# A change to a kernel

A Trainium2 kernel in raw Bass. Each change is traced through the code before it is run; then its result is given, and at the end why.

## The inputs

From the reference program:

~~~python
D_MODEL = 1024
BATCH = 1
SEQ = 512
DEPTH = 2
DEC_BATCH = 8
DEC_SEQ = 1
PAST_LEN = 256
PAGE_SIZE = 128
N_PAGES = PAST_LEN // PAGE_SIZE
HEAD_DIM = 64
W_A = D_MODEL // 2
W_B = D_MODEL - W_A
H_A = W_A // HEAD_DIM
H_B = W_B // HEAD_DIM
H_IDX = 4
D_IDX = 64
TOPK_MAX = 256
D_FF = 4 * D_MODEL
ROPE_THETA = 10000.0
EPS = 1e-6
Q_BLOCK = 128
RET_CHUNK = 128
COL_SIZES = (W_A, W_A, W_A, H_IDX * D_IDX, D_IDX, H_IDX, W_B, W_B, W_B, W_B)
N_IN = sum(COL_SIZES)
kernel_name = "hymba_dsa_retention_decoder_step"
F32 = jnp.float32
_drawn_inputs = setup_inputs
def setup_inputs(seed: int = 0) -> dict:
    key = jax.random.key(seed)
    ks = jax.random.split(key, 20)
    used = DEC_BATCH * N_PAGES
    n_pool = used + max(1, used // 4)
    nrm = jax.random.normal
    def gain(k, shape):
        return 1.0 + 0.05 * nrm(k, shape, F32)
    page_table = jax.random.permutation(ks[0], n_pool)[:used].reshape(DEC_BATCH, N_PAGES).astype(jnp.int32)
    return {
        "x_prompt": nrm(ks[1], (BATCH, SEQ, D_MODEL), F32),
        "x_sample": nrm(ks[2], (DEC_BATCH, DEC_SEQ, D_MODEL), F32),
        "cache_k": nrm(ks[3], (DEPTH, n_pool, PAGE_SIZE, H_A, HEAD_DIM), F32),
        "cache_v": nrm(ks[4], (DEPTH, n_pool, PAGE_SIZE, H_A, HEAD_DIM), F32),
        "cache_kidx": nrm(ks[5], (DEPTH, n_pool, PAGE_SIZE, D_IDX), F32),
        "state_ret": nrm(ks[6], (DEPTH, DEC_BATCH, H_B, HEAD_DIM, HEAD_DIM), F32),
        "page_table": page_table,
        "w_in": nrm(ks[7], (DEPTH, D_MODEL, N_IN), F32) * D_MODEL ** -0.5,
        "w_out": nrm(ks[8], (DEPTH, D_MODEL, D_MODEL), F32) * D_MODEL ** -0.5,
        "g_ret": gain(ks[9], (DEPTH, W_B)),
        "g_mix_pre": gain(ks[10], (DEPTH, D_MODEL)),
        "g_mix_post": gain(ks[11], (DEPTH, D_MODEL)),
        "g_ffn_pre": gain(ks[12], (DEPTH, D_MODEL)),
        "g_ffn_post": gain(ks[13], (DEPTH, D_MODEL)),
        "w_up": nrm(ks[14], (DEPTH, D_MODEL, D_FF), F32) * D_MODEL ** -0.5,
        "w_down": nrm(ks[15], (DEPTH, D_FF, D_MODEL), F32) * D_FF ** -0.5,
    }
def setup_inputs(seed=0):
    import zlib
    import numpy as np
    out = dict(_drawn_inputs(seed))
    spreads = {}
    factors = {}
    for name, (base, spread) in spreads.items():
        noise = np.random.default_rng([zlib.crc32(name.encode()), seed]).standard_normal(out[name].shape)
        drawn = base * np.exp(spread * noise) if base else spread * noise
        out[name] = __import__('jax').numpy.asarray(drawn.astype(out[name].dtype))
    for name, factor in factors.items():
        out[name] = (out[name] * factor).astype(out[name].dtype)
    return out
~~~

## The kernel

This version passes the check below. Parts that the changes do not touch are left out, as marked.

~~~python
import numpy as np
import concourse.bass as bass
from concourse import mybir
from contextlib import ExitStack
F32 = mybir.dt.float32
I32 = mybir.dt.int32
ALU = mybir.AluOpType
ACT = mybir.ActivationFunctionType
AX_X = mybir.AxisListType.X
D = 1024
DEPTH = 2
SEQ = 512
NB = 8
PAGE = 128
NPAGES = 2
PAST = PAGE * NPAGES
L = PAST + 1
HD = 64
NH = 8
NI = 4
# ... lines 21 to 24 left out
HALVES = (slice(0, SEQ // 2), slice(SEQ // 2, TOK))
# ... lines 26 to 30 left out
W = 512
W_IDX = NI * HD + HD + NI
# ... lines 33 to 35 left out
SLOTS = 4
# ... lines 37 to 42 left out
BLOCKED = (4, 5, 6)
# ... lines 44 to 62 left out
def parts_of(c):
    return len(BLOCKS) if c in BLOCKED else TILES
def done_base(c):
    return sum(parts_of(m) for m in range(c))
def read_base(c):
    return sum(1 if m in BLOCKED else TILES for m in range(c))
# ... lines 69 to 73 left out
def block_cost(c, i):
    if c in BLOCKED:
        return 8 if BLOCKS[i] else 4
    return 16 if tile_order(c)[i] < NT else 4
def head_steps(c, i):
# ... lines 79 to 81 left out
    n = ATT_BLOCKS.index((c, i))
# ... lines 83 to 122 left out
def product_number(q, n):
    return PRODUCTS.index((q, n)) + 1
def product_last(q):
    return max(product_number(q, n) for n in ROLES)
def sum_number(q, n):
    return SUMS.index((q, n)) + 1
def bank_before(q, n):
    found, bank = None, BANKS[q][ROLES[n]]
    for a, b in PRODUCTS[0:PRODUCTS.index((q, n))]:
        if BANKS[a][ROLES[b]] == bank:
            found = a, ROLES[b]
    return None if found == (q, ROLES[n]) else found
def opens(n):
    return n in (1, 4, 5, 6)
def unit_of(q):
    kind, half, i = STAGES[q]
    u = U_FFN + 2 * half * U_UP
    return [u + i] if kind == "up" else [u + U_UP + 2 * i, u + U_UP + 2 * i + 1]
def quad(q, which):
    kind, half, i = STAGES[q]
    return {"11": (2 * i, 0), "12": (2 * i, 1), "21": (2 * i + 1, 0), "22": (2 * i + 1, 1)}[which]
def adds_up(q):
    return STAGES[q][0:2] == ("down", 1)
def down_ready(q, which):
    p = STAGES[q][2]
    if p < 2:
        return 4 * p + ("11", "22", "21", "12").index(which) + 1
    return 9 + ("11", "21", "22", "12").index(which) // 2 * 4 + {"11": 2 * p - 4, "21": 2 * p - 3, "22": p - 2, "12": p}[which]
PER_LAYER = dict(
# ... lines 152 to 158 stand in the diff
    ssc_read=1, sbias_ready=1, smx_ready=2, sp_ready=2, om_ready=2, att_read=32, p_ready=32, gate_ready=5,
    kbd_ready=4, attm_ready=8, sbd_ready=4, qtd_ready=3, o_read=5, gvar_ready=5, b_ready=5, sret_ready=1, sopart=1,
    rstd_ready=6, x_ready=32, hn_ready=16, ht_ready=16, u2_ready=24, u3_ready=24, c22_ready=24, c21_ready=24,
    c12_ready=24, ft_ready=64, c11_dve=4, dn_ready=16, knew_done=8, gain_ready=5, osq_ready=5,
    pads_ready=2, sq_used=54, s_ready=96, kidx_in=256, gains_in=32, state_in=16, out_ki=32, out_k=32, out_v=32,
    out_r=48, bounce=64, bounce_o=16, w_slot0=208, w_slot1=208, w_slot2=224, w_slot3=224, c_slot0=128, c_slot1=128,
    c_slot2=128, c_slot3=128)
def item_bank(n):
    return n % 2
def square_first(norm, h, k):
    return [s for s in SQUARES if s[0:2] == (norm, h)][0] == (norm, h, k)
def square_direct(norm, h, k):
    return (norm, h) == (4, 1) and k in (4, 6)
def squares_of(layer):
    return [s for s in SQUARES if s[0] < 5 or layer < DEPTH - 1]
def square_number(layer, norm, h, k):
    order = squares_of(layer)
    n = order.index((norm, h, k)) + 1
    return n, sum(1 for s in order[0:n] if not square_first(*s) and not square_direct(*s))
def counter():
    n = {}
    def up(sem):
        n[sem.num] = n.get(sem.num, 0) + 1
        return n[sem.num]
    return n, up
def build(nc, x, w_idx, w_all, gains, g_first, g_ret, cache_k, cache_v, cache_ki, state, pages, tab_cos, tab_sin,
# ... lines 185 to 187 left out
    with ctx:
# ... lines 189 to 193 left out
        wring = [sb(f"wring{i}", [P, UNIT]) for i in range(SLOTS)]
        BIG = 4 * TILES * W + 3 * 4 * SEQ
        FFT, SUM_AT, SUM_SET = (KD + FT) * TOK, BIG + 2368, 1024
        arena = sb("arena", [P, BIG + CSLOTS * 4 * L + 3 * W + 256 + 384 + 512])
# ... lines 198 to 244 left out
        cs1, cs2 = quarter(kbd_flat, 0), quarter(kbd_flat, 2 * W)
# ... lines 246 to 288 left out
        def sem(name):
            s = ctx.enter_context(nc.semaphore(name))
            if name in PER_LAYER:
                per_layer[s.num] = PER_LAYER[name]
            return s
# ... lines 294 to 305 left out
        last_upd = sem("last_upd")
        y_mm = sem("y_mm")
        y_read = sem("y_read")
        sq_ready = sem("sq_ready")
        sq_used = sem("sq_used")
        stat_mm = sem("stat_mm")
        std_ready = sem("std_ready")
        rstd_ready = sem("rstd_ready")
        tok_mm = sem("tok_mm")
        tok_std = sem("tok_std")
        rtok_ready = sem("rtok_ready")
        h_ready = sem("h_ready")
        proj_done = sem("proj_done")
        proj_read = sem("proj_read")
        proj_p1 = sem("proj_p1")
        proj_c11 = sem("proj_c11")
        proj_p5 = sem("proj_p5")
        proj_u2 = sem("proj_u2")
        proj_u3 = sem("proj_u3")
        proj_c22 = sem("proj_c22")
        proj_c12 = sem("proj_c12")
# ... lines 327 to 332 stand in the diff
        tr_read = sem("tr_read")
        ts_mm = sem("ts_mm")
        ts_read = sem("ts_read")
        dot_mm = sem("dot_mm")
        dot_read = sem("dot_read")
        comb_done = sem("comb_done")
        sdot_mm = sem("sdot_mm")
        srelu_done = sem("srelu_done")
        wx_ready = sem("wx_ready")
        wm_mm = sem("wm_mm")
        wm_ready = sem("wm_ready")
        ssc_mm = sem("ssc_mm")
        ssc_read = sem("ssc_read")
        sbias_ready = sem("sbias_ready")
        bias_ready = sem("bias_ready")
        knew_done = sem("knew_done")
        cache_used = sem("cache_used")
        smx_ready = sem("smx_ready")
        sp_exp = sem("sp_exp")
        sp_ready = sem("sp_ready")
        spt_mm = sem("spt_mm")
# ... lines 354 to 367 left out
        sig_ready = sem("sig_ready")
# ... lines 369 to 416 left out
        w_slot = [sem(f"w_slot{i}") for i in range(SLOTS)]
# ... lines 418 to 430 left out
        def block_read(c, i):
            if c in BLOCKED and BLOCKS[i]:
                taken = {1: proj_p1, 2: proj_c11, 6: proj_u2, 5: proj_p5, 7: proj_u3, 3: proj_c12, 4: proj_c21}[BLOCKS[i]]
                return taken, BLOCKED.index(c) + 1
            return proj_read, read_base(c) + (1 if c in BLOCKED else i + 1)
# ... lines 436 to 442 left out
        def chunk_block(c, which):
            a, b = int(which[0]) - 1, int(which[1]) - 1
            v = wring[(2 * c + b) % SLOTS][:].rearrange("p (k n) -> p k n", n=W)
            return v[:, :, a * 2 * P:(a + 1) * 2 * P]
        def tokens_of(c):
            return {4: zr[1], 5: zr[0], 6: gate}[c]
        def quad_of(c, which):
            a, b = int(which[0]) - 1, int(which[1]) - 1
            return tokens_of(c)[:, 2 * b:2 * b + 2, a * 2 * P:(a + 1) * 2 * P]
        def product_bank(c, n):
            return ps[:, bank_of(c, BLOCKS.index(n)), 0:W].rearrange("p (t n) -> p t n", t=2)
        def product_at(c, n):
            return done_base(c) + BLOCKS.index(n) + 1
        def past(s):
            return now[0] * per_layer.get(s.num, 0)
        def unit_used(u):
            if u < U_PROJ:
                return proj_done, done_base(u // 2 + 1)
# ... lines 461 to 476 left out
        def early_block(q, which):
            v = wring[(U_PROJ + U_OUT + q // 2) % SLOTS][:].rearrange("p (i b j n) -> p i b j n", i=2, b=2, n=P)
            return v[:, q % 2, int(which[1]) - 1]
        def block_at(q, which):
            units = unit_of(q)
            a, b = int(which[0]) - 1, int(which[1]) - 1
            if len(units) == 1:
                v = wring[units[0] % SLOTS][:].rearrange("p (a b j n) -> p a b j n", a=2, b=2, n=P)
                return v[:, a, b]
            return wring[units[a] % SLOTS][:].rearrange("p (j b n) -> p b j n", b=2, n=P)[:, b]
        @block.sync
        def _(sp):
# ... lines 489 to 497 left out
            for l in range(DEPTH):
# ... lines 499 to 501 left out
                def unit(u):
                    if u >= SLOTS:
                        sm, v = unit_used(u - SLOTS)
                        sp.wait_ge(sm, past(sm) + v)
                    elif l:
                        sp.wait_ge(st_mm, past(st_mm) - PER_LAYER["st_mm"] + unit_used(UNITS - SLOTS + u)[1])
                    if U_PROJ + U_OUT <= u < U_FFN:
                        first = U_PROJ + U_OUT + 2 * (u - U_PROJ - U_OUT) - 2
                        src = w_all[l:l + 1, first:first + 2, :, 0:UNIT // 2].rearrange("a b p n -> p (a b) n")
                        dst = wring[u % SLOTS][:].rearrange("p (i n) -> p i n", i=2)
                    else:
                        at = u - 2 if u < U_FFN else u - 2 - U_HALF
                        src, dst = w_all[l:l + 1, at:at + 1].rearrange("a b p n -> (a b p) n"), wring[u % SLOTS][:]
                    sp.dma_start(dst, src).then_inc(w_slot[u % SLOTS], 16)
                def cache_tile(i):
# ... lines 517 to 519 left out
                    for j in range(NPAGES):
                        pid = page[b * NPAGES + j]
                        if i < NB:
                            src = cache_k[l:l + 1, bass.ds(pid, 1)].rearrange("a b (h p) k -> p (a b h) k", p=P)
                            dst = c[:].rearrange("p (h k) -> p h k", k=L)[:, :, j * PAGE:(j + 1) * PAGE]
                        else:
                            src = cache_v[l:l + 1, bass.ds(pid, 1)].rearrange("a b k n -> (a b k) n")
                            dst = c[:, j * W:(j + 1) * W]
                        sp.dma_start(dst, src).then_inc(c_slot[i % CSLOTS], 16)
                if l:
                    for u in range(2):
                        sp.wait_ge(st_mm, past(st_mm) - PER_LAYER["st_mm"] + unit_used(UNITS - SLOTS + u)[1])
# ... lines 532 to 577 left out
        def _(pe):
            mm = nc.tensor.matmul
            counts, up = counter()
            def unit_here(u):
                if u < 2 and now[0]:
                    pe.wait_ge(next_w[u], 16 * now[0])
                if u >= 2:
                    pe.wait_ge(w_slot[u % SLOTS], past(w_slot[u % SLOTS]) + 16 * (u // SLOTS + (u % SLOTS >= 2)))
# ... lines 586 to 607 left out
            def first_chunk():
                for k in range(KD):
# ... lines 610 to 613 left out
                    for t in range(NT):
                        last = mm(ps[:, bank_of(0, t), 0:W_IDX], h_feat[:, k, token_cols(t)], wt, start=(k == 0), stop=(k == KD - 1))
                        if k == KD - 1:
                            last.then_inc(proj_done, 1)
# ... lines 618 to 621 left out
            def sample_tile(c, i, k):
                wt = wring[(2 * c + k // 4) % SLOTS]
# ... lines 624 to 628 left out
            def project(c, between):
                width = W if c else W_IDX
                for i, t in enumerate(tile_order(c)):
                    if c == 0 and now[0] == 0 and t < NT:
                        continue
                    if i == 0:
                        unit_here(2 * c)
                    if bank_taken(c, i):
                        taken, value = bank_taken(c, i)
                        pe.wait_ge(taken, past(taken) + value)
                    for k in range(KD):
                        if i == 0 and k == 4:
                            unit_here(2 * c + 1)
                        if c == 0 and now[0] and t in (0, SEQ // 2 // P):
                            pe.wait_ge(h_ready, past(h_ready) - 2 * KD + (KD if t else 0) + k + 1)
                        if t < NT:
                            wt = wring[(2 * c + k // 4) % SLOTS][:, (k % 4) * width:(k % 4 + 1) * width]
                            last = mm(ps[:, bank_of(c, i), 0:width], h_feat[:, k, token_cols(t)], wt,
                                      start=(k == 0), stop=(k == KD - 1))
                        else:
                            last = sample_tile(c, i, k)
                        if k < KD - 1:
# ... lines 651 to 656 stand in the diff
                    if i < 2:
                        unit_here(2 * c + i)
# ... lines 659 to 673 stand in the diff
                        t, j = divmod(k, 4)
                        low, high = slice(t * P, (t + 1) * P), slice((t + 2) * P, (t + 3) * P)
                        if n == 0:
                            last = sample_tile(c, i, k)
                        else:
                            a = {1: chunk_block(c, "11"), 2: chunk_block(c, "12"), 3: chunk_block(c, "12"),
                                 4: chunk_block(c, "22"), 5: cs1, 6: cs2, 7: chunk_block(c, "21")}[n][:, j, :]
                            b = {1: h_feat[:, j, low], 2: h_feat[:, 4 + j, low], 3: h_feat[:, 4 + j, high], 4: in4[:, j, low],
                                 5: (last_in1 if c == 6 else in1)[:, j, low], 6: in2[:, j, low], 7: in3[:, j, low]}[n]
                            last = mm(product_bank(c, n)[:, t, :], b, a, start=(opens(n) and k == 0), stop=(j == 3),
                                      skip_group_check=True)
                        if k < KD - 1:
                            between(i, k)
                    last.then_inc(proj_done, 1)
                    between(i, KD - 1)
            def transpose_group(z, c0, c1):
                g = counts.get(tr_mm.num, 0) - past(tr_mm)
                if g >= 2:
                    pe.wait_ge(tr_read, past(tr_read) + g - 1)
                for t in range(NT):
                    last = nc.tensor.transpose(ps[0:c1 - c0, 4 + g % 2, t * P:(t + 1) * P], z[:, t, c0:c1], idn[:])
                last.then_inc(tr_mm, 1)
# ... lines 696 to 712 left out
            def beside_q(i, k):
# ... lines 714 to 721 left out
                if 1 <= i <= 3 and k % 4 == 1:
                    j = 4 * (i - 1) + k // 2
                    b, h = 1 + j // NI, j % NI
                    if j == 0:
                        pe.wait_ge(tr_read, past(tr_read) + 3)
                    else:
                        pe.wait_ge(dot_read, past(dot_read) + j)
# ... lines 729 to 732 left out
                if (i, k) == (3, KD - 1):
                    pe.wait_ge(kidx_in, past(kidx_in) + 16 * NB * NPAGES)
                    pe.wait_ge(ts_read, past(ts_read) + 1)
# ... lines 736 to 739 left out
            def beside_k(i, k):
# ... lines 741 to 745 left out
                if (i, k) == (0, KD - 1):
                    pe.wait_ge(wm_ready, past(wm_ready) + 1)
                    pe.wait_ge(srelu_done, past(srelu_done) + 1)
# ... lines 749 to 751 left out
                if (i, k) == (1, KD - 1):
                    pe.wait_ge(rope_done, past(rope_done) + 2 * TILES)
                    pe.wait_ge(dot_read, past(dot_read) + 3 * NI)
# ... lines 755 to 759 left out
            def beside_v(i, k):
                if (i, k) == (1, KD - 1):
                    pe.wait_ge(rope_done, past(rope_done) + 3 * TILES)
                    pe.wait_ge(ts_read, past(ts_read) + 2)
# ... lines 764 to 785 left out
            def attend(i):
# ... lines 787 to 801 left out
                if i < NT * NH and i % 2 == 0:
                    b, h = divmod(i, NH)
                    if i == 0:
                        pe.wait_ge(tr_read, past(tr_read) + 11)
# ... lines 806 to 825 left out
            def beside_qb(i, k):
                if (i, k) == (0, 3):
                    sample_scores(1)
                if (i, k) == (1, 5):
                    pe.wait_ge(ssc_read, past(ssc_read) + 1)
                    pe.wait_ge(ts_read, past(ts_read) + 3)
# ... lines 832 to 910 left out
            def beside_vb(i, k):
# ... lines 912 to 918 left out
                if (i, k) == (1, 5):
                    pe.wait_ge(tr_read, past(tr_read) + 19)
# ... lines 921 to 930 left out
            def item(n):
# ... lines 932 to 935 left out
                for k in range(KD):
                    last = mm(ps[:, item_bank(n), 0:span(h)], wring[u % SLOTS][:, (m % 2 * KD + k) * P:(m % 2 * KD + k + 1) * P],
# ... lines 938 to 1050 left out
        def _(act):
# ... lines 1052 to 1068 left out
            for dst, src in loads:
                act.dma_start(dst, src).then_inc(const_in, 16)
            act.wait_ge(zeroed, 1)
            act.wait_ge(first_h, KD)
            def square(norm, h, k, src):
                number, added = square_number(now[0], norm, h, k)
                if square_first(norm, h, k):
                    if norm > 2:
                        act.wait_ge(stat_mm, past(stat_mm) + {(3, 0): 1, (3, 1): 3, (4, 0): 2, (4, 1): 4, (5, 0): 5, (5, 1): 6}[norm, h])
                    dst = ssum[:, HALVES[h]]
                elif square_direct(norm, h, k):
                    dst = direct_square(k)
                else:
                    if added >= 3:
                        act.wait_ge(sq_used, past(sq_used) + added - 2)
                    dst = sqr[added % 2][:, 0:span(h)]
                nc.scalar.activation(dst, src, ACT.Square).then_inc(sq_ready, 1)
# ... lines 1086 to 1113 left out
            def evacuate(c, i):
                t = NT if c in BLOCKED else tile_order(c)[i]
# ... lines 1116 to 1118 left out
                act.wait_ge(proj_done, past(proj_done) + done_base(c) + i + 1)
                if c in (3, 7):
                    dst, sc = v_tok[0:r, t, :], 0
                elif c in BLOCKED:
                    dst, sc = tokens_of(c)[0:r, t, :], (1 if c == 5 else 0)
                else:
# ... lines 1125 to 1127 left out
                    dst, sc = raw[m % 3][0:r, 0:(W if c else W_IDX - NI)], 0
                pieces = sample_cols(c) if t == NT else [(0, W if c else W_IDX)]
                for g, (c0, c1) in enumerate(pieces):
# ... lines 1131 to 1137 left out
                    nc.scalar.activation(dst[:, c0:c1], ps[rr, bank_of(c, i), 0:c1 - c0], ACT.Copy,
                                         scale=rtok[rr, sc, t:t + 1]).then_inc(done, 1)
                    act.wait_ge(done, up(done))
            def gate_sigmoid(n):
# ... lines 1142 to 1144 left out
                act.wait_ge(proj_done, past(proj_done) + product_at(6, 7))
                nc.scalar.activation(e, gate[0:r, t, :], ACT.Sigmoid).then_inc(sig_ready, 1)
                act.wait_ge(sig_ready, up(sig_ready))
            def take_p1(c):
                if c == 5:
                    act.wait_ge(out_k, past(out_k) + 32)
                act.wait_ge(proj_done, past(proj_done) + product_at(c, 1))
                nc.scalar.activation(quad_of(c, "21"), product_bank(c, 1), ACT.Copy).then_inc(proj_p1, 1)
                act.wait_ge(proj_p1, up(proj_p1))
            def take_p5(c):
                act.wait_ge(proj_done, past(proj_done) + product_at(c, 5))
                nc.scalar.activation(quad_of(c, "22"), product_bank(c, 5), ACT.Copy).then_inc(proj_p5, 1)
                act.wait_ge(proj_p5, up(proj_p5))
            def scaled(c, which, src, done):
                a, b = int(which[0]) - 1, int(which[1]) - 1
                for e in range(2):
                    t = 2 * b + e
                    sm = done if e else act_step
                    nc.scalar.activation(quad_of(c, which)[:, e, :], src[:, e, :], ACT.Copy,
                                         scale=rtok[:, 1 if c == 5 else 0, t:t + 1]).then_inc(sm, 1)
                    act.wait_ge(sm, up(sm))
            def take_first(c):
                act.wait_ge(proj_done, past(proj_done) + product_at(c, 2))
                scaled(c, "11", product_bank(c, 2), proj_c11)
            def scale_quad(c, which, summed):
                act.wait_ge(summed, past(summed) + BLOCKED.index(c) + 1)
                scaled(c, which, quad_of(c, which), proj_scaled)
# ... lines 1172 to 1180 left out
            def beside(c, i, s):
# ... lines 1182 to 1185 left out
                if (c, i, s) == (5, 1, 0):
# ... lines 1187 to 1189 left out
                    scale_quad(4, "21", proj_c21)
# ... lines 1191 to 1194 left out
                if (c, i, s) == (6, 0, 1):
                    scale_quad(5, "21", proj_c21)
# ... lines 1197 to 1202 left out
            def take_groups(dsts):
                for d in dsts:
                    act.wait_ge(tr_mm, counts.get(tr_read.num, 0) + 1)
                    src = ps[:, 4 + (counts.get(tr_read.num, 0) - past(tr_read)) % 2, :]
                    if d is kdup:
# ... lines 1208 to 1210 left out
                        nc.scalar.activation(kdup[HD:P], keys, ACT.Copy).then_inc(tr_read, 1)
                        act.wait_ge(tr_read, up(tr_read))
                    else:
                        nc.scalar.activation(d, src, ACT.Copy).then_inc(tr_read, 1)
                        act.wait_ge(tr_read, up(tr_read))
# ... lines 1216 to 1275 left out
            def relu_square(q, which, summed, done):
                m, h = quad(q, which)
# ... lines 1278 to 1283 left out
            def final_square(q, which):
                m, h = quad(q, which)
                act.wait_ge(dn_ready, past(dn_ready) + down_ready(q, which))
                square(4, h, m, osb[:, m, HALVES[h]])
            for l in range(DEPTH):
# ... lines 1289 to 1301 left out
                nc.scalar.activation(kit[:, :, PAST], ps[0:HD, 7, NI * NB:(NI + 1) * NB], ACT.Copy).then_inc(ts_read, 1)
                act.wait_ge(ts_read, up(ts_read))
                act.dma_start(ki_out[bass.ds(l, 1)].rearrange("a (t p) n -> p (a t) n", p=P), zr[0][:, 0:NT, NI * HD:(NI + 1) * HD]).then_inc(out_ki, 16)
                act.dma_start(kis_out[bass.ds(l, 1)].rearrange("a p n -> (a p) n"), zr[0][0:NB, NT, NI * HD:(NI + 1) * HD]).then_inc(out_ki, 16)
                for j in range(3 * NI):
# ... lines 1307 to 1310 left out
                    nc.scalar.activation(s_sb[j % 2][:, 0:(b + 1) * P], ps[:, 4 + j % 2, 0:(b + 1) * P], ACT.Relu).then_inc(dot_read, 1)
                    act.wait_ge(dot_read, up(dot_read))
# ... lines 1313 to 1315 left out
                nc.scalar.activation(rs[:], ps[:, 2:4, 0:L], ACT.Relu).then_inc(srelu_done, 1)
                act.wait_ge(srelu_done, up(srelu_done))
# ... lines 1318 to 1328 left out
                nc.scalar.activation(qs[HD:P, :, 1:104:34], q_s[HD:P], ACT.Copy).then_inc(ts_read, 1)
                act.wait_ge(ts_read, up(ts_read))
# ... lines 1331 to 1336 left out
                nc.scalar.activation(kTs[:], ps[:, 7, 0:4 * NB].rearrange("p (h b) -> p h b", b=NB), ACT.Copy).then_inc(ts_read, 1)
                act.wait_ge(ts_read, up(ts_read))
# ... lines 1339 to 1368 left out
                scale_quad(6, "21", proj_c21)
# ... lines 1370 to 1517 left out
        def _(dve):
# ... lines 1519 to 1521 left out
            for k in range(1, KD):
# ... lines 1523 to 1525 left out
                v.tensor_tensor(ssum[:], ssum[:], (pt_sbw[1][:, 0:TOK], p_sbw[1])[k % 2][:], ALU.add).then_inc(first_sum, 1)
# ... lines 1527 to 1535 left out
            def inverse(h, dst):
                dve.wait_ge(std_ready, counts.get(rstd_ready.num, 0) + 1)
                v.reciprocal(dst[:, HALVES[h]], std[:, HALVES[h]]).then_inc(rstd_ready, 1)
                dve.wait_ge(rstd_ready, up(rstd_ready))
            def rope(c, i):
                nh = NH if c else NI + 1
                t, r = i, rows(i)
                if c in BLOCKED:
                    if t < NT:
                        dve.wait_ge(proj_scaled, past(proj_scaled) + 3 * BLOCKED.index(c) + (3 if t < 2 else 2))
# ... lines 1546 to 1564 left out
                v.tensor_tensor(zt, zt, rope_tmp[0:r, 0:nh * HD], ALU.add).then_inc(rope_done, 1)
                dve.wait_ge(rope_done, up(rope_done))
            def chunk_u2(c):
                dve.wait_ge(proj_p1, past(proj_p1) + BLOCKED.index(c) + 1)
                dve.wait_ge(proj_done, past(proj_done) + product_at(c, 6))
                v.tensor_tensor(quad_of(c, "12"), product_bank(c, 6), quad_of(c, "21"), ALU.add).then_inc(proj_u2, 1)
                dve.wait_ge(proj_u2, up(proj_u2))
            def chunk_u3(c):
                dve.wait_ge(proj_done, past(proj_done) + product_at(c, 7))
                v.tensor_tensor(quad_of(c, "21"), product_bank(c, 7), quad_of(c, "21"), ALU.add).then_inc(proj_u3, 1)
                dve.wait_ge(proj_u3, up(proj_u3))
            def chunk_c22(c):
                dve.wait_ge(proj_p5, past(proj_p5) + BLOCKED.index(c) + 1)
                v.tensor_tensor(quad_of(c, "22"), quad_of(c, "22"), quad_of(c, "21"), ALU.add).then_inc(proj_c22, 1)
                dve.wait_ge(proj_c22, up(proj_c22))
            def chunk_c12(c):
                dve.wait_ge(proj_done, past(proj_done) + product_at(c, 3))
                v.tensor_tensor(quad_of(c, "12"), product_bank(c, 3), quad_of(c, "12"), ALU.add).then_inc(proj_c12, 1)
                dve.wait_ge(proj_c12, up(proj_c12))
            def chunk_c21(c):
                dve.wait_ge(proj_done, past(proj_done) + product_at(c, 4))
                v.tensor_tensor(quad_of(c, "21"), quad_of(c, "21"), product_bank(c, 4), ALU.subtract).then_inc(proj_c21, 1)
                dve.wait_ge(proj_c21, up(proj_c21))
            def combine(j):
                b, h = 1 + j // NI, j % NI
                dve.wait_ge(dot_read, past(dot_read) + j + 1)
# ... lines 1591 to 1594 left out
                else:
                    v.scalar_tensor_tensor(sc[b], r, wi[:, b, h:h + 1], sc[b], ALU.mult, ALU.add).then_inc(comb_done, 1)
                    dve.wait_ge(comb_done, up(comb_done))
                if h == NI - 1:
                    v.tensor_tensor(sc[b][:, b * P:(b + 1) * P], sc[b][:, b * P:(b + 1) * P], causal_bias[:], ALU.add).then_inc(dve_step, 1)
# ... lines 1600 to 1609 left out
            def masked_max(i):
# ... lines 1611 to 1615 left out
                v.tensor_tensor_reduce(out=s_sb[c][:, 0:n], in0=ps[:, 4 + c, 0:n], in1=masks[b],
                                       scale=-ATT_SCALE, scalar=3e38, op0=ALU.add, op1=ALU.min,
                                       accum_out=neg_mx[:, c:c + 1]).then_inc(att_read, 1)
                dve.wait_ge(att_read, up(att_read))
            def attend(i):
                if i < NT * NH and i % 2 == 0:
                    masked_max(i)
                    masked_max(i + 1)
                if 1 <= i <= NT * NH:
                    j = i - 1
                    n, c = (j // NH + 1) * P, j % 2
                    dve.wait_ge(p_exp, past(p_exp) + j + 1)
                    v.reciprocal(rinv[:, c:c + 1], rsum[:, j % P_SLOTS:j % P_SLOTS + 1]).then_inc(dve_step, 1)
                    dve.wait_ge(dve_step, up(dve_step))
                    p = p_sb[j % P_SLOTS][:, 0:n]
                    v.tensor_scalar(p, p, rinv[:, c:c + 1], None, ALU.mult).then_inc(p_ready, 1)
                    dve.wait_ge(p_ready, up(p_ready))
            def gate_mult(n):
                t = GATE_ORDER[n]
                r = rows(t)
                dve.wait_ge(sig_ready, past(sig_ready) + n + 1)
                dve.wait_ge(gain_ready, past(gain_ready) + n + 1)
                v.tensor_tensor(gate[0:r, t, :], gate[0:r, t, :], gate_tmp[t][0:r], ALU.mult).then_inc(gate_ready, 1)
                dve.wait_ge(gate_ready, up(gate_ready))
# ... lines 1640 to 1646 stand in the diff
            stv = st[:].rearrange("p (d e) -> p d e", e=HD)
            def sample_state(q):
                d8 = slice(8 * q, 8 * q + 8)
                tv = rt[0][:].rearrange("p (d e) -> p d e", e=HD)
                if q == 0:
                    dve.wait_ge(bounce, past(bounce) + 64)
                    dve.wait_ge(state_in, past(state_in) + 16)
                v.tensor_tensor(tv, kr[:, d8].rearrange("p (d o) -> p d o", o=1).to_broadcast([P, 8, HD]),
                                vr[:].rearrange("p (o e) -> p o e", o=1).to_broadcast([P, 8, HD]), ALU.mult).then_inc(dve_step, 1)
                dve.wait_ge(dve_step, up(dve_step))
                sq = st[:, 512 * q:512 * (q + 1)]
                done = sret_ready if q == 3 else dve_step
                v.scalar_tensor_tensor(sq, sq, gam[:], rt[0][:], ALU.mult, ALU.add).then_inc(done, 1)
                dve.wait_ge(done, up(done))
                v.tensor_tensor(tv, stv[:, d8, :], qr[:, d8].rearrange("p (d o) -> p d o", o=1).to_broadcast([P, 8, HD]), ALU.mult).then_inc(dve_step, 1)
                dve.wait_ge(dve_step, up(dve_step))
                dst = op[:] if q == 0 else rt[1][:, 0:HD]
                v.tensor_reduce(dst, rt[0][:].rearrange("p (d e) -> p e d", e=HD), AX_X, ALU.add).then_inc(dve_step, 1)
                dve.wait_ge(dve_step, up(dve_step))
                if q:
                    done = sopart if q == 3 else dve_step
                    v.tensor_tensor(op[:], op[:], rt[1][:, 0:HD], ALU.add).then_inc(done, 1)
# ... lines 1669 to 1677 left out
            def next_state(c):
# ... lines 1679 to 1681 left out
                for e in range(2):
# ... lines 1683 to 1687 left out
                    else:
# ... lines 1689 to 1691 left out
                        v.tensor_tensor(s_bd[rr, :, cc], s_tmp[rr], su[rr, :, cc], ALU.add).then_inc(done, 1)
# ... lines 1693 to 1697 left out
            def centre(t):
# ... lines 1699 to 1701 left out
                v.tensor_reduce(gn_mu[0:r, t, :], ov, AX_X, ALU.add).then_inc(dve_step, 1)
# ... lines 1703 to 1705 left out
                v.tensor_tensor(oc[0:r, t, :].rearrange("p (h d) -> p h d", d=HD), ov,
                                gn_mu[0:r, t, :].rearrange("p (h o) -> p h o", o=1).to_broadcast([r, NH, HD]), ALU.subtract).then_inc(o_read, 1)
                dve.wait_ge(o_read, up(o_read))
            def variance(t):
                r = rows(t)
                dve.wait_ge(osq_ready, past(osq_ready) + t + 1)
                v.tensor_reduce(gn_var[0:r, t, :], osq[0:r].rearrange("p (h d) -> p h d", d=HD), AX_X, ALU.add).then_inc(gvar_ready, 1)
# ... lines 1713 to 1723 left out
            def update(g, h, k):
# ... lines 1725 to 1730 left out
                v.tensor_tensor(x_feat[:, k, hc], x_feat[:, k, hc], upd[:, hc], ALU.add).then_inc(x_ready, 1)
# ... lines 1732 to 1738 left out
            def hidden_sums(j):
                b11, b12, b22 = h_feat[:, j, lo], h_feat[:, j, hi], h_feat[:, 4 + j, hi]
                v.tensor_tensor(ht3[:, j, :], b22, b12, ALU.subtract).then_inc(ht_ready, 1)
                dve.wait_ge(ht_ready, up(ht_ready))
                v.tensor_tensor(h_feat[:, j, hi_low], h_feat[:, j, hi_low], b11, ALU.subtract).then_inc(ht_ready, 1)
                dve.wait_ge(ht_ready, up(ht_ready))
                v.tensor_tensor(ht2[:, j, :], b22, b12, ALU.subtract).then_inc(ht_ready, 1)
                dve.wait_ge(ht_ready, up(ht_ready))
            def hidden_last(j):
                v.tensor_tensor(ht4[:, j, :], ht2[:, j, 0:SEQ // 2], h_feat[:, 4 + j, lo], ALU.subtract).then_inc(ht_ready, 1)
                dve.wait_ge(ht_ready, up(ht_ready))
            def square_sum(q, n):
# ... lines 1751 to 1753 left out
                if n == 0:
                    dve.wait_ge(f22_ready, past(f22_ready) + a)
                    dve.wait_ge(f12_ready, past(f12_ready) + a)
                    v.tensor_tensor(ft3[:, j, :], b22, b12, ALU.subtract).then_inc(ft_ready, 1)
                elif n == 1:
                    dve.wait_ge(f11_ready, past(f11_ready) + a)
                    v.tensor_tensor(ff[:, 2 * j, hi_low], ff[:, 2 * j, hi_low], b11, ALU.subtract).then_inc(ft_ready, 1)
                elif n == 2:
                    v.tensor_tensor(ft2[:, j, :], b22, b12, ALU.subtract).then_inc(ft_ready, 1)
                else:
                    dve.wait_ge(f21_ready, past(f21_ready) + a)
                    v.tensor_tensor(ft4[:, j, :], ft2[:, j, 0:SEQ // 2], b21, ALU.subtract).then_inc(ft_ready, 1)
# ... lines 1766 to 1769 left out
            def place(q, which):
                m, h = quad(q, which)
                return (ff if STAGES[q][0] == "up" else osb)[:, m, HALVES[h]]
            def second_sum(q):
                dve.wait_ge(st_mm, past(st_mm) + product_number(q, 6))
                dve.wait_ge(p1_ready, past(p1_ready) + q + 1)
                v.tensor_tensor(u2s[q % 2], ps[:, BANKS[q]["Y"], 0:WIDE], p1_at(q), ALU.add).then_inc(u2_ready, 1)
                dve.wait_ge(u2_ready, up(u2_ready))
            def third_sum(q):
                y, p1 = ps[:, BANKS[q]["Y"], 0:WIDE], p1_at(q)
                if adds_up(q):
                    x, bank = place(q, "11"), ps[:, BANKS[q]["X"], 0:SEQ // 2]
                    dve.wait_ge(st_mm, past(st_mm) + product_number(q, 2))
                    v.tensor_tensor(x, x, bank, ALU.add).then_inc(c11_dve, 1)
# ... lines 1784 to 1787 left out
                v.tensor_tensor(u3s[q % 2], y, p1, ALU.add).then_inc(u3_ready, 1)
                dve.wait_ge(u3_ready, up(u3_ready))
                if adds_up(q):
                    for which, u in (("21", u3s[q % 2][:, 0:SEQ // 2]), ("22", u3s[q % 2]), ("12", u2s[q % 2])):
                        o = place(q, which)
                        v.tensor_tensor(o, o, u, ALU.add).then_inc(dve_step, 1)
                        dve.wait_ge(dve_step, up(dve_step))
            def take_c22(q):
                dve.wait_ge(st_mm, past(st_mm) + product_number(q, 5))
                o = place(q, "22")
                v.tensor_tensor(o, o if adds_up(q) else u3s[q % 2], ps[:, BANKS[q]["W"], 0:WIDE], ALU.add).then_inc(c22_ready, 1)
                dve.wait_ge(c22_ready, up(c22_ready))
            def take_c21(q):
                dve.wait_ge(st_mm, past(st_mm) + product_number(q, 4))
                o = place(q, "21")
                v.tensor_tensor(o, o if adds_up(q) else u3s[q % 2][:, 0:SEQ // 2], ps[:, BANKS[q]["Z"], 0:SEQ // 2], ALU.subtract).then_inc(c21_ready, 1)
                dve.wait_ge(c21_ready, up(c21_ready))
            def take_c12(q):
                dve.wait_ge(st_mm, past(st_mm) + product_number(q, 3))
                o = place(q, "12")
                v.tensor_tensor(o, o if adds_up(q) else u2s[q % 2], ps[:, BANKS[q]["W"], 0:WIDE], ALU.add).then_inc(c12_ready, 1)
                dve.wait_ge(c12_ready, up(c12_ready))
            def report(q, which, taken):
# ... lines 1811 to 1817 left out
                v.reciprocal(rtok[:, 0, ts], std_tok[:, ts]).then_inc(dve_step, 1)
                dve.wait_ge(dve_step, up(dve_step))
                v.tensor_scalar(rtok[:, 1, ts], rtok[:, 0, ts], HD ** -0.5, None, ALU.mult).then_inc(dve_step, 1)
                dve.wait_ge(dve_step, up(dve_step))
                v.tensor_scalar(rtok[:, 2, ts], rtok[:, 0, ts], NI ** -0.5 * HD ** -0.5, None, ALU.mult).then_inc(rtok_ready, 1)
                dve.wait_ge(rtok_ready, up(rtok_ready))
            def own_values(g):
                dve.wait_ge(cache_used, past(cache_used) + NB + 4 * g + 4)
                dve.wait_ge(vrep_ready, past(vrep_ready) + g + 1)
                v.scalar_tensor_tensor(vrep[:, g, :], vrep[:, g, :], ps_s[:, g, PAST:L], ps[:, 2 + g, :],
                                       ALU.mult, ALU.add).then_inc(dve_step, 1)
                dve.wait_ge(dve_step, up(dve_step))
                vg = vrep[:, g, :].rearrange("p (h d) -> p h d", d=HD)
                v.tensor_tensor(vg, vg, dg[:].rearrange("p (h o) -> p h o", o=1).to_broadcast([P, NH, HD]), ALU.mult).then_inc(om_ready, 1)
                dve.wait_ge(om_ready, up(om_ready))
            def ahead(c, i):
                if i == 7:
                    chunk_c12(c)
                if i == 0:
                    chunk_c21(c - 1)
                if i == 4:
                    chunk_u2(c)
# ... lines 1840 to 1845 stand in the diff
                if (c, i, s) == (4, 6, 1):
# ... lines 1847 to 1852 stand in the diff
                if (c, i, s) == (6, 6, 0):
                    decayed_keys(2)
                if (c, i, s) == (6, 6, 1):
                    decayed_keys(3)
            sc = masks
            for l in range(DEPTH):
                now[0] = l
                if l == 0:
                    token_scales(0)
                    token_scales(1)
                    dve.wait_ge(tabs_in, 32)
                rope(0, 0)
                rope(0, 1)
                if l:
                    token_scales(1)
                for i in range(2, TILES):
                    rope(0, i)
                if l == 0:
                    dve.wait_ge(const_in, 16 * CONSTS)
                wv = wi[0:NB, NT:TILES, :]
                v.tensor_tensor(wx[:].rearrange("b g (q h) -> b (g q) h", h=32)[:, :, 0:NI],
# ... lines 1874 to 1937 left out
                for c in range(NT):
# ... lines 1939 to 1945 left out
                    if c == 3:
                        dve.wait_ge(bounce_o, past(bounce_o) + 16)
                        v.tensor_tensor(o_s[:].rearrange("b (h e) -> b h e", e=HD), op2[:, :, 0, :], op2[:, :, 1, :], ALU.add).then_inc(dve_step, 1)
# ... lines 1949 to 2029 left out
        def _(pool):
# ... lines 2031 to 2039 left out
            def add_square(norm, h, k):
# ... lines 2041 to 2043 left out
                if not square_first(norm, h, k):
                    hc = HALVES[h]
                    added = square_number(now[0], norm, h, k)[1]
                    nc.gpsimd.tensor_tensor(ssum[:, hc], ssum[:, hc], sqr[added % 2][:, 0:span(h)], ALU.add).then_inc(sq_used, 1)
                    pool.wait_ge(sq_used, up(sq_used))
            def sum_pair(q, n):
                assert past(s_ready) + sum_number(q, n) == counts.get(s_ready.num, 0) + 1
                if n == 1:
                    for u in unit_of(q):
                        pool.wait_ge(w_slot[u % SLOTS], past(w_slot[u % SLOTS]) + 16 * (u // SLOTS + (u % SLOTS >= 2)))
# ... lines 2054 to 2057 left out
                a11, a12, a21, a22 = (block_at(q, which) for which in ("11", "12", "21", "22"))
                s1, s2 = sums_at(q, 1), sums_at(q, 2)
                dst, in0, in1, op = {1: (s1, a21, a22, ALU.add), 2: (s2, s1, a11, ALU.subtract),
                                     3: (a21, a11, a21, ALU.subtract), 4: (a12, a12, s2, ALU.subtract)}[n]
                nc.gpsimd.tensor_tensor(dst, in0, in1, op).then_inc(s_ready, 1)
                pool.wait_ge(s_ready, up(s_ready))
            def input_sum(n):
# ... lines 2065 to 2076 left out
                dst, in0, in1_ = {1: (in1, b12, b11), 2: (in2, b22, in1), 3: (in3, b22, b12), 4: (in4, in2, b21),
                                  5: (last_in1, b12, b11)}[n]
                for e in range(4):
                    nc.gpsimd.tensor_tensor(dst[:, e], in0[:, e], in1_[:, e], ALU.subtract).then_inc(in_sums, 1)
                    pool.wait_ge(in_sums, up(in_sums))
            def chunk_sum(c, n):
                q = BLOCKED.index(c)
                if n == 1:
                    for u in (2 * c, 2 * c + 1):
                        pool.wait_ge(w_slot[u % SLOTS], past(w_slot[u % SLOTS]) + 16 * (u // SLOTS + (u % SLOTS >= 2)))
                    if q:
                        pool.wait_ge(proj_done, past(proj_done) + product_at(BLOCKED[q - 1], 5))
                    else:
                        pool.wait_ge(dot_mm, past(dot_mm) + 3 * NI)
                if n == 3:
                    pool.wait_ge(proj_done, past(proj_done) + product_at(c, 0))
                if n == 4:
                    pool.wait_ge(proj_done, past(proj_done) + product_at(c, 2))
                a11, a12, a21, a22 = (chunk_block(c, which) for which in ("11", "12", "21", "22"))
                dst, in0, in1_, op = {1: (cs1, a21, a22, ALU.add), 2: (cs2, cs1, a11, ALU.subtract),
                                      3: (a21, a11, a21, ALU.subtract), 4: (a12, a12, cs2, ALU.subtract)}[n]
                for e in range(4):
                    nc.gpsimd.tensor_tensor(dst[:, e], in0[:, e], in1_[:, e], op).then_inc(chunk_sums, 1)
                    pool.wait_ge(chunk_sums, up(chunk_sums))
            def weight_sums(q):
                sum_pair(q, 1)
                sum_pair(q, 2)
                sum_pair(q, 3)
            def last_sum(q):
                sum_pair(q, 4)
            for l in range(DEPTH):
                now[0] = l
                pool.wait_ge(ts_read, past(ts_read) + 3)
                for b in range(NB):
                    if b >= CSLOTS:
                        pool.wait_ge(cache_used, past(cache_used) + b - CSLOTS + 1)
                    kc = cring[b % CSLOTS][:].rearrange("p (h k) -> p h k", k=L)
                    nc.gpsimd.tensor_copy(kc[:, :, PAST], kTs[:, :, b]).then_inc(knew_done, 1)
                    pool.wait_ge(knew_done, up(knew_done))
                input_sum(1)
                input_sum(2)
                input_sum(3)
                chunk_sum(4, 1)
                chunk_sum(4, 2)
                input_sum(4)
                chunk_sum(4, 3)
                chunk_sum(4, 4)
# ... lines 2124 to 2131 stand in the diff
                    pool.wait_ge(sig_ready, past(sig_ready) + n + 1)
                    nc.gpsimd.tensor_tensor(gate[0:r, t, :], gate[0:r, t, :], gret[0:r, :], ALU.mult).then_inc(gain_ready, 1)
                    pool.wait_ge(gain_ready, up(gain_ready))
                for c in range(NT):
                    centred_squares(c)
                centred_squares(NT)
                for a in (p1s, p1_more):
                    nc.gpsimd.memset(a[:, :, SEQ // 2:WIDE], 0.0).then_inc(pads_ready, 1)
                    pool.wait_ge(pads_ready, up(pads_ready))
                for norm, h, k in SQUARES:
                    if norm < 4:
                        add_square(norm, h, k)
                weight_sums(0)
                pool.wait_ge(ht_ready, past(ht_ready) + 16)
                last_sum(0)
                for q in range(1, EARLY):
                    weight_sums(q)
                    last_sum(q)
                weight_sums(EARLY)
                for q in range(EARLY, LAST + 1):
                    last_sum(q)
# ... lines 2153 to 2164 left out
                for norm, h, k in order[order.index((4, 1, 5)):]:
# ... lines 2166 to 2253 left out
~~~

## The check

Each version is built for the chip and then run in the instruction-level simulator with its race detector on. The run must end, and the outputs must be finite and agree with the reference within bounds. A version can fail by a data race, a semaphore race, a deadlock, NaN or inf, wrong values, a read of memory that it has not written, or a refusal by the build. The simulator fills memory that was never written with NaN and refuses most reads of bytes that still belong to an earlier tile.

## Change 1, to the kernel above

~~~diff
--- before.py
+++ after.py
@@ -152,7 +152,7 @@
     proj_done=49, tok_mm=2, tr_mm=19, ts_mm=3, dot_mm=12, sdot_mm=1, wm_mm=1, ssc_mm=1, cache_used=16,
     vrep_mm=1, spt_mm=1, att_mm=32, pt_mm=32, pv_mm=32, as_mm=1, ra_mm=8, su_mm=4, o_mm=4, bt_mm=5, mt_done=16,
     stat_mm=6, st_mm=168, tok_std=6, proj_read=28, proj_p1=3, proj_c11=3, proj_p5=3, proj_u2=3, proj_u3=3, proj_c22=3, proj_c12=3,
-    proj_c21=3, proj_scaled=9, in_sums=20, chunk_sums=48, sig_ready=5, tr_read=19, ts_read=3, dot_read=12, srelu_done=1,
+    proj_c21=3, proj_scaled=9, in_sums=20, chunk_sums=32, gate_sums=4, sig_ready=5, tr_read=19, ts_read=3, dot_read=12, srelu_done=1,
     wm_ready=1, sp_exp=2, vrep_ready=2, spt_ready=1, p_exp=32, pt_ready=32, as_read=1, blk_read=4,
     gstd_ready=5, bt_read=5, sq_ready=64, wo_read=16, std_ready=6, h_ready=32, p1_ready=24, c11_act=20, f11_ready=16,
     f22_ready=16, f21_ready=16, f12_ready=16, rtok_ready=2, rope_done=25, wx_ready=1, comb_done=12, bias_ready=3,
@@ -327,6 +327,7 @@
         proj_c21 = sem("proj_c21")
         proj_scaled = sem("proj_scaled")
         in_sums = sem("in_sums")
+        gate_sums = sem("gate_sums")
         chunk_sums = sem("chunk_sums")
         rope_done = sem("rope_done")
         tr_mm = sem("tr_mm")
@@ -651,6 +652,11 @@
                             between(i, k)
                     last.then_inc(proj_done, 1)
                     between(i, KD - 1)
+            def sums_here(c, n):
+                if c == 6:
+                    pe.wait_ge(gate_sums, past(gate_sums) + n)
+                else:
+                    pe.wait_ge(chunk_sums, past(chunk_sums) + 4 * (4 * BLOCKED.index(c) + n))
             def project_blocks(c, between):
                 q = BLOCKED.index(c)
                 for i, n in enumerate(BLOCKS):
@@ -659,15 +665,15 @@
                     taken, value = bank_taken(c, i)
                     pe.wait_ge(taken, past(taken) + value)
                     if n == 6:
-                        pe.wait_ge(chunk_sums, past(chunk_sums) + 4 * (4 * q + 2))
+                        sums_here(c, 2)
                         pe.wait_ge(in_sums, past(in_sums) + 4 * 2)
                     if n == 5 and c == 6:
                         pe.wait_ge(in_sums, past(in_sums) + 4 * 5)
                     if n == 7:
-                        pe.wait_ge(chunk_sums, past(chunk_sums) + 4 * (4 * q + 3))
+                        sums_here(c, 3)
                         pe.wait_ge(in_sums, past(in_sums) + 4 * 3)
                     if n == 3:
-                        pe.wait_ge(chunk_sums, past(chunk_sums) + 4 * (4 * q + 4))
+                        sums_here(c, 4)
                     if n == 4:
                         pe.wait_ge(in_sums, past(in_sums) + 4 * 4)
                     for k in range(KD):
@@ -1640,7 +1646,6 @@
             def decayed_keys(t):
                 if t == 0:
                     dve.wait_ge(proj_done, past(proj_done) + product_at(6, 5))
-                    dve.wait_ge(chunk_sums, past(chunk_sums) + 4 * 4 * len(BLOCKED))
                 v.tensor_tensor(kbd[:, t, :].rearrange("p (h d) -> p h d", d=HD), zr[0][:, t, :].rearrange("p (h d) -> p h d", d=HD),
                                 kdec[:].rearrange("p (h o) -> p h o", o=1).to_broadcast([P, NH, HD]), ALU.mult).then_inc(kbd_ready, 1)
                 dve.wait_ge(kbd_ready, up(kbd_ready))
@@ -1840,6 +1845,22 @@
                 if c > 4 and i == 6:
                     chunk_u3(c)
                     chunk_c22(c)
+            def weight_sum(n):
+                if n == 1:
+                    for u in (12, 13):
+                        dve.wait_ge(w_slot[u % SLOTS], past(w_slot[u % SLOTS]) + 16 * (u // SLOTS + (u % SLOTS >= 2)))
+                    dve.wait_ge(chunk_sums, past(chunk_sums) + 4 * 4 * 2)
+                    dve.wait_ge(proj_done, past(proj_done) + product_at(5, 5))
+                if n == 3:
+                    dve.wait_ge(proj_done, past(proj_done) + product_at(6, 0))
+                if n == 4:
+                    dve.wait_ge(proj_done, past(proj_done) + product_at(6, 2))
+                a11, a12, a21, a22 = (chunk_block(6, which) for which in ("11", "12", "21", "22"))
+                dst, in0, in1_, op = {1: (cs1, a21, a22, ALU.add), 2: (cs2, cs1, a11, ALU.subtract),
+                                      3: (a21, a11, a21, ALU.subtract), 4: (a12, a12, cs2, ALU.subtract)}[n]
+                v.tensor_tensor(dst, in0, in1_, op).then_inc(gate_sums, 1)
+                dve.wait_ge(gate_sums, up(gate_sums))
+            sums_beside = {(6, 0, 0): 1, (6, 1, 0): 2, (6, 2, 1): 3, (6, 3, 1): 4}
             turns = {(5, 0, 1): (4, 2), (5, 2, 0): (4, 3), (5, 3, 0): (4, 0), (5, 4, 0): (4, 1), (5, 5, 0): (5, NT),
                      (6, 0, 1): (5, 2), (6, 2, 0): (5, 3), (6, 3, 0): (5, 0), (6, 4, 0): (5, 1)}
             def beside(c, i, s):
@@ -1847,6 +1868,8 @@
                     own_values(1)
                 if (c, i, s) in turns:
                     rope(*turns[c, i, s])
+                if (c, i, s) in sums_beside:
+                    weight_sum(sums_beside[c, i, s])
                 if (c, i, s) == (6, 5, 0):
                     decayed_keys(0)
                     decayed_keys(1)
@@ -2124,8 +2147,6 @@
                 for n in range(1, 5):
                     chunk_sum(5, n)
                 input_sum(5)
-                for n in range(1, 5):
-                    chunk_sum(6, n)
                 pool.wait_ge(gains_in, past(gains_in) + 32)
                 for n, t in enumerate(GATE_ORDER):
                     r = rows(t)
~~~

### Trace

1. The diff, in order.
- `PER_LAYER`: `chunk_sums` goes from 48 to 32, and a new `gate_sums=4` is added.
- A semaphore `gate_sums` is allocated.
- PE gains `sums_here(c, n)`: for chunk 6 it waits on `gate_sums`, otherwise on `chunk_sums`.
- The waits before products 6, 7 and 3 go through it.
- `decayed_keys(0)` loses its wait for 48 `chunk_sums`.
- DVE gains `weight_sum(n)`, which writes `cs1`, `cs2` (in `kbd_flat`) and blocks 21 and 12 of units 12 and 13 in `wring`. It is called at four `(6, i, s)` keys.
- Pool loses `chunk_sum(6, n)`.

2. Counts. Pool runs `chunk_sum` for chunks 4 and 5 only: 2 chunks x 4 sums x 4 slices = 32 per layer, matching `chunk_sums=32`. For c=4, PE waits for 8, 12 and 16; for c=5, for 24, 28 and 32. The last is `4 * (4*1 + 4)` = 32, which Pool reaches. In layer 1 the base is 32 and the last target 64, which equals the total. DVE increments `gate_sums` once per n, 4 per layer, and PE waits for 2, 3 and 4, then 6, 7 and 8. Each semaphore has one incrementing engine, and that engine waits with `up(...)` after every increment. No second increment can meet these waits.

3. Are the blocks ordered so that the sums arrive in time? There are 8 blocks per blocked chunk: `proj_done=49` is 5 x 5 + 3 x 8. The `BLOCKS` line is left out. The printed uses suggest 1, 0, 2, 6, 5, 7, 3, 4: `ahead` takes u2 at i=4, u3 and c22 at 6, c12 at 7, and c21 in the next chunk. The position of 0 among the first three is inferred from the split between `chunk_sum` n=3 and n=4 waits. With this order, PE needs sum 2 at block 3, sum 3 at block 5 and sum 4 at block 6. DVE makes them at keys (6,1,0), (6,2,1) and (6,3,1), all in earlier blocks.

4. Do those four keys occur? A key that is never visited would leave PE waiting for ever. `head_steps` and `ATT_BLOCKS` are partly left out. `block_cost` gives 8 to a product block and 4 to the sample block. The printed keys fit two steps per 8 and one per 4: (4,6,1), (5,0,1), (5,1,0), (6,0,1), (6,6,0), (6,6,1). At about that rate chunks 5 and 6 have some 15 steps each, and the end of chunk 4 supplies the few left for 32 heads and their tail. The four new keys take only s=0 at i=1, and s=1 at i=2 and i=3, as that rate allows. The printed lines do not prove it, so some doubt remains.

5. `weight_sum(1)` on DVE reads units 12 and 13. The waits are `w_slot[0]` and `w_slot[1]` at past + 16 * 3 = 48. Unit 0 or 1 is covered by `next_w` or left-out preloading, and PE's `unit_here` uses the same formula: units 4, 8 and 12 make 48. The DMA increments by 16, and the Trainium skill's "DMA: Bandwidth & Descriptors" says that only the full increment means the data has landed. Units 4, 8 and 12 are separated by waits on `proj_done`, so the counts of two loads in flight do not mix. The next load into slot 0, unit 16, waits for `done_base(7 + ...)` values beyond chunk 6's products, so it cannot overtake this read.

6. Does writing `cs1` catch a reader? Product 5 of chunk 5 reads it, and `proj_done >= product_at(5,5)` covers that. Pool's last read of `cs1` is `chunk_sum(5,2)`, covered by `chunk_sums >= 32`. `cs2` is written by sum 2. Its old readers are product 6 of chunk 5, which precedes product 5 in PE order, and Pool's `chunk_sum(5,4)`, the 32nd increment. Both are covered by the waits at n=1. The TensorE page states that matmuls complete in program order.

7. Writing the weight blocks. Sum 3 writes block 21 in place. The raw block is read by the sample product 0, and n=3 waits `product_at(6,0)`. Sum 1 read it earlier on DVE, and its completion was awaited. Product 7 reads the new value after `gate_sums` 3. Sum 4 writes block 12, which products 0 and 2 read; the n=3 and n=4 waits cover both. Product 3 reads it after `gate_sums` 4. Product 1 reads block 11, which nothing writes. Product 5 of chunk 6 has no direct wait for `cs1`, but PE has already waited for sum 2 at product 6, and sum 2 follows sum 1 on DVE.

8. Is each DVE read-after-write guarded? Sum 2 reads `cs1` just written, and sum 4 reads `cs2`. The VectorE page warns that the drain does not make this safe. The line `dve.wait_ge(gate_sums, up(gate_sums))` after each instruction closes it.

9. Operand legality. The destination is `[P, 4, 256]` in fp32. `chunk_block` gives `[P, 4, 256]` with row step 512, and Pool indexed the same views by `[:, e]`. All operands are in SBUF across all partitions, so both inputs start in the same quadrant. Full overlap in place is element for element, and `tensor_tensor` has no 2-port mode. Nothing reaches PSUM.

10. Removed wait in `decayed_keys`. It guarded `kbd` against Pool's reads of `cs1` and `cs2`. Pool's reads for chunks 4 and 5 are already behind DVE's wait for 32. The chunk 6 reads are now DVE's own, completed by step (6,3,1), while `decayed_keys(0)` runs at (6,5,0). PE's reads of `cs2` and `cs1` end by product 5, still awaited through `product_at(6, 5)`.

11. Can DVE and PE wait on each other? At (6,0,0) DVE needs Pool's 32, which needs at most `product_at(5,2)`, plus units 12 and 13, loaded after chunk 4. `ahead` at i=0 waits for product 4 of chunk 5, so PE is at that point anyway. At (6,2,1) DVE needs product 0, and at (6,3,1) product 2, both before block 3 in the inferred order. PE's block 3 needs sum 2 from (6,1,0), already done. The attention step of the same key depends on `att_read` and `p_ready` from steps before `beside`. No cycle appears.

12. Pool now reaches the gate earlier. `gains_in` and `sig_ready` still precede its multiply, and `gate_sigmoid` waits for `product_at(6, 7)`, which is later than the products that the removed calls awaited. Later Pool writes therefore keep at least that ordering. `input_sum(5)` keeps its place after chunk 5; its waits are left out and the diff does not touch them. Any further wait on `chunk_sums` in left-out lines is not visible.

13. Weighing. The riskiest new access is DVE's in-place write of blocks 21 and 12 while PE still multiplies chunk 6. It is closed by `proj_done` at `product_at(6, 0)` and `product_at(6, 2)`, and for PE by `gate_sums`. The remaining doubt is whether all four keys are visited, which the printed costs and keys support. The forecast is that the version passes.

Verdict before the run: it passes the check (chance of passing: 84 in 100).

### Result

The version passed the check. It also gave the right result on a Trainium2 chip.

## Why change 1 passed

A near version failed with a data race:

~~~text
RaceCondition: Single-core race (core 0)
READ(arena) without proper synchronization with prior op WRITE(arena) which is Pool instruction #248, but this READ is only synchronized with Pool instructions through #247.
Prior Instruction I-14150 :  PL TensorTensor wait:S[dot_mm]>=24 out=[dt.float32@arena_set+14336:[[23184, 128], [1, 256]]] in=[dt.float32@wring0_set+256:[[2048, 128], [1, 256]], dt.float32@wring1_set+256:[[2048, 128], [1, 256]]] op=AluOpType.add  update:S[chunk_sums]++1
[cut]
~~~

From that version to this one (the hunks that bear on the fault; 2 others are left out):

~~~diff
--- before.py
+++ after.py
@@ -153,5 +153,5 @@
     vrep_mm=1, spt_mm=1, att_mm=32, pt_mm=32, pv_mm=32, as_mm=1, ra_mm=8, su_mm=4, o_mm=4, bt_mm=5, mt_done=16,
     stat_mm=6, st_mm=168, tok_std=6, proj_read=28, proj_p1=3, proj_c11=3, proj_p5=3, proj_u2=3, proj_u3=3, proj_c22=3, proj_c12=3,
-    proj_c21=3, proj_scaled=9, in_sums=20, chunk_sums=36, sig_ready=5, tr_read=19, ts_read=3, dot_read=12, srelu_done=1,
+    proj_c21=3, proj_scaled=9, in_sums=20, chunk_sums=32, gate_sums=4, sig_ready=5, tr_read=19, ts_read=3, dot_read=12, srelu_done=1,
     wm_ready=1, sp_exp=2, vrep_ready=2, spt_ready=1, p_exp=32, pt_ready=32, as_read=1, blk_read=4,
     gstd_ready=5, bt_read=5, sq_ready=64, wo_read=16, std_ready=6, h_ready=32, p1_ready=24, c11_act=20, f11_ready=16,
@@ -328,4 +328,5 @@
         proj_scaled = sem("proj_scaled")
         in_sums = sem("in_sums")
+        gate_sums = sem("gate_sums")
         chunk_sums = sem("chunk_sums")
         rope_done = sem("rope_done")
@@ -1853,7 +1859,6 @@
                 dst, in0, in1_, op = {1: (cs1, a21, a22, ALU.add), 2: (cs2, cs1, a11, ALU.subtract),
                                       3: (a21, a11, a21, ALU.subtract), 4: (a12, a12, cs2, ALU.subtract)}[n]
-                v.tensor_tensor(dst, in0, in1_, op).then_inc(chunk_sums, 1)
-                up(chunk_sums)
-                dve.wait_ge(chunk_sums, past(chunk_sums) + 4 * 4 * 2 + n)
+                v.tensor_tensor(dst, in0, in1_, op).then_inc(gate_sums, 1)
+                dve.wait_ge(gate_sums, up(gate_sums))
             sums_beside = {(6, 0, 0): 1, (6, 1, 0): 2, (6, 2, 1): 3, (6, 3, 1): 4}
             turns = {(5, 0, 1): (4, 2), (5, 2, 0): (4, 3), (5, 3, 0): (4, 0), (5, 4, 0): (4, 1), (5, 5, 0): (5, NT),
~~~

The easiest place to break was the accounting of `chunk_sums`, because sums on one counter now come from two engines. The passing version gives DVE its own semaphore, `gate_sums`. `chunk_sums` is then raised by Pool only, 32 times per layer, so `past(chunk_sums)` and Pool's local `up(chunk_sums)` agree.

In the near version DVE also raised `chunk_sums` (`chunk_sums=36`), while Pool's own `counter()` saw only its 32. The message names the write: a Pool add with `dot_mm>=24`, which is 12 + 3 * 4, so slice 0 of `chunk_sum(4, 1)` in the second layer, writing `cs1`. Once DVE's four increments of the first layer are in, the semaphore stands at 36. Pool's waits after the four slices ask for 33 to 36, which that value already meets. The reader is cut off; it is likely `chunk_sum(4, 2)` on Pool, since PE's first wait there asks for 36 + 8 = 44.

The deciding rule comes from code and message: a wait on a semaphore proves one of its increments only if its count cannot be met without that increment; here, in the second layer, Pool's count had to include DVE's four. In-place writes of blocks 21 and 12 stay behind `proj_done` at `product_at(6, 0)` and `product_at(6, 2)`. The near version on a chip was not run.

The trace in hindsight. The forecast was right. Step 2 decided it: one incrementing engine per semaphore, with totals of 32 and 4.
Step 5 is false in "values beyond chunk 6's products". `unit_used(12)` gives `done_base(7)`, 4 * 5 + 3 * 8 = 44, which is the last product of chunk 6 itself. The order still holds, since product 3 waits for all four sums.
Steps 3 and 4 rested on inference, because the `BLOCKS` line and most of the `head_steps` lines are left out. The pass shows that the run ends, so the sums PE waits for are made, and settles step 4's doubt about the keys. Step 12's doubt about unseen waits on `chunk_sums` is settled only as far as the run found no fault.

To carry over. When work moves to another engine but keeps a shared semaphore, compare each engine's local count with the total of all increments, in the second layer as well; a separate semaphore per incrementing engine keeps the two equal.
